# A change to a kernel

A Trainium2 kernel in Tile. Each change is traced through the code before it is run; then its result is given, and at the end why.

## The inputs

From the reference program:

~~~python
D_MODEL = 2048
BATCH = 1
SEQ = 256
DEPTH = 1
D_MIX = D_MODEL
ATTN_WIDTH = D_MIX // 2
HGRN_WIDTH = D_MIX - ATTN_WIDTH
ATTN_HEAD_DIM = 128
N_ATTN_HEADS = ATTN_WIDTH // ATTN_HEAD_DIM
HGRN_HEAD_DIM = 128
N_HGRN_HEADS = HGRN_WIDTH // HGRN_HEAD_DIM
IN_COLS = 3 * ATTN_WIDTH + 4 * HGRN_WIDTH
MOBA_BLOCK = 256
MOBA_TOPK = 3
MOBA_Q_BLOCK = 64
HGRN_CHUNK = 64
N_GROUPS = 4
EXPERTS_PER_GROUP = 4
N_EXPERTS = N_GROUPS * EXPERTS_PER_GROUP
TOPK_IN_GROUP = 2
D_EXPERT = D_MODEL // 2
RMS_EPS = 1e-6
kernel_name = "hymba_moba_hgrn2_hmoe_block"
_drawn_inputs = setup_inputs
def setup_inputs(seed: int = 0) -> dict:
    key = jax.random.key(seed)
    ks = jax.random.split(key, 16)
    f32 = jnp.float32
    def nrm(k, shape, scale):
        return jax.random.normal(k, shape, f32) * scale
    return {
        "x": nrm(ks[0], (BATCH, SEQ, D_MODEL), 1.0),
        "norm_mix_g": 1.0 + nrm(ks[1], (DEPTH, D_MODEL), 0.02),
        "w_in": nrm(ks[2], (DEPTH, D_MODEL, IN_COLS), D_MODEL ** -0.5),
        "hgrn_lb_logits": nrm(ks[3], (DEPTH + 1, HGRN_WIDTH), 0.5),
        "hgrn_out_norm_g": 1.0 + nrm(ks[4], (DEPTH, HGRN_HEAD_DIM), 0.02),
        "w_out": nrm(ks[5], (DEPTH, D_MIX, D_MODEL), D_MIX ** -0.5),
        "norm_ffn_g": 1.0 + nrm(ks[6], (DEPTH, D_MODEL), 0.02),
        "w_group_router": nrm(ks[7], (DEPTH, D_MODEL, N_GROUPS), D_MODEL ** -0.5),
        "b_group_router": nrm(ks[8], (DEPTH, N_GROUPS), 0.01),
        "w_expert_router": nrm(ks[9], (DEPTH, N_GROUPS, D_MODEL, EXPERTS_PER_GROUP), D_MODEL ** -0.5),
        "b_expert_router": nrm(ks[10], (DEPTH, N_GROUPS, EXPERTS_PER_GROUP), 0.01),
        "w_gate": nrm(ks[11], (DEPTH, N_EXPERTS, D_MODEL, D_EXPERT), D_MODEL ** -0.5),
        "w_up": nrm(ks[12], (DEPTH, N_EXPERTS, D_MODEL, D_EXPERT), D_MODEL ** -0.5),
        "w_down": nrm(ks[13], (DEPTH, N_EXPERTS, D_EXPERT, D_MODEL), D_EXPERT ** -0.5),
        "final_norm_g": 1.0 + nrm(ks[14], (D_MODEL,), 0.02),
    }
def setup_inputs(seed=0):
    import zlib
    import numpy as np
    out = dict(_drawn_inputs(seed))
    spreads = {}
    factors = {'hgrn_out_norm_g': 3.393,
     'b_group_router': 6.41,
     'b_expert_router': 21.365,
     'final_norm_g': 7.759,
     'norm_ffn_g': 4.038}
    for name, (base, spread) in spreads.items():
        noise = np.random.default_rng([zlib.crc32(name.encode()), seed]).standard_normal(out[name].shape)
        drawn = base * np.exp(spread * noise) if base else spread * noise
        out[name] = __import__('jax').numpy.asarray(drawn.astype(out[name].dtype))
    for name, factor in factors.items():
        out[name] = (out[name] * factor).astype(out[name].dtype)
    return out
~~~

## The kernel

This version passes the check below. Parts that the changes do not touch are left out, as marked.

~~~python
from collections import deque
from contextlib import ExitStack, nullcontext
import concourse.bass as bass
import concourse.tile as tile
from concourse import mybir
from concourse.bass import ds
from concourse._compat import with_exitstack
F32 = mybir.dt.float32
F32R = mybir.dt.float32r
BF16 = mybir.dt.bfloat16
I32 = mybir.dt.int32
U8 = mybir.dt.uint8
AF = mybir.ActivationFunctionType
ALU = mybir.AluOpType
AX = mybir.AxisListType
PSUM = bass.MemoryType.PSUM
P = 128
T = 256
NT = 2
D = 2048
NC = D // P
H = 8
DH = 128
NG = 4
NE = 16
DE = 1024
CAP = 64
EPS = 1e-6
SCALE = DH ** -0.5
FAR = 1000.0
LEVELS = (1, 2, 4, 8, 16, 32, 64)
# ... lines 32 to 39 left out
):
    nc = tc.nc
    mm = nc.tensor.matmul
    V = nc.vector
    S = nc.scalar
    cst = ctx.enter_context(tc.tile_pool(name="cst", bufs=1, side="left"))
    xpool = ctx.enter_context(tc.tile_pool(name="xpool", bufs=1, side="left"))
    cm = tc.alloc_tile_pool(name="cm", bufs=1, side="right")
    arena = ctx.enter_context(tc.tile_pool(name="arena", bufs=1, side="left"))
    pm = tc.alloc_tile_pool(name="pm", bufs=1, space=PSUM)
    def single(s, shape, dtype=F32, name="ar"):
        return arena.tile(shape, dtype, name=name, tag=f"s{s}")
    def double(d, shape, dtype=F32, name="ar"):
        return arena.tile(shape, dtype, name=name, tag=f"d{d}")
    shared = {k: double(k, [P, 2, 2048], name=f"sh{k}") for k in (1, 2, 3, 8)}
    def half(s):
        if s == 0:
            return single(0, [P, 2048], name="sg")
        return shared[s[0]][:, s[1]]
    def pair(s):
        t = half(s).rearrange("p (a b) -> p a b", a=2)
        return t[:, 0], t[:, 1]
    def pbig():
        return pm.tile([P, 1024], F32, name="pp", tag="pp", bufs=2)
    def psmall():
        return pm.tile([P, 512], F32, name="pw", tag="pw", bufs=3)
# ... lines 66 to 79 left out
    lastraw = None
    def issue_raw(i, hs=None):
        nonlocal lastraw
        if i < len(wseq):
            src, c, k, col = wseq[i]
            w = 2048 // k
            raw = half((8, i % 2)).rearrange("p (k w) -> p k w", k=k)
            for h in hs or ((0, k),):
                lastraw = nc.sync.dma_start(
                    out=raw[:, h[0]:h[1]], in_=src[:, c + h[0]:c + h[1], col:col + w]).ins
            raws[i] = raw
    X = xpool.tile([P, NT, D], F32, name="X")
    xv = x[0].rearrange("(n p) d -> p n d", p=P)
    grow = cm.tile([16, P], F32, name="grow")
    S.dma_start(out=grow, in_=norm_mix_g.rearrange("o (c p) -> (o c) p", p=P))
    rows = cm.tile([32, P], F32, name="rows")
    frow = cst.tile([16, P], F32, name="frow")
    def load_x(a, b):
        nc.sync.dma_start(out=X[:, :, a:b], in_=xv[:, :, a:b])
# ... lines 99 to 102 left out
    def more_raw(a, b):
        nc.sync.dma_start(out=first_raw[:, a:b], in_=src0[:, c0_ + a:c0_ + b, col0_:col0_ + 512])
# ... lines 105 to 111 left out
    S.dma_start(out=rows[0:16], in_=norm_ffn_g.rearrange("o (c p) -> (o c) p", p=P))
    S.dma_start(out=rows[16:32], in_=hgrn_lb_logits.rearrange("a (h p) -> (a h) p", p=P))
    S.dma_start(out=frow, in_=final_norm_g.rearrange("(c p) -> c p", p=P))
    gfe = cst.tile([P, NC], F32, name="gfe")
    ident = cst.tile([P, P], F32, name="ident")
# ... lines 117 to 119 left out
    ones_f = cm.tile([P, 1], F32, name="ones_f")
    nc.gpsimd.memset(ones_f, 1.0)
    masks = {}
    for m in LEVELS[:5]:
        nb = 64 // m
        mf = cm.tile([P, nb, m], F32, name="mf", tag="mf", bufs=2)
# ... lines 126 to 130 left out
        mk = cm.tile([P, nb, m], U8, name=f"mask{m}")
        nc.gpsimd.tensor_copy(mk, mf)
        masks[m] = mk
    dist0 = cm.tile([P, P], F32, name="dist0")
    dist1 = cm.tile([P, T], F32, name="dist1")
# ... lines 136 to 141 left out
    slot = cst.tile([P, P], F32, name="slot")
    nc.gpsimd.iota(slot.rearrange("p (a s) -> p a s", a=2), pattern=[[0, 2], [1, CAP]],
                   base=-int(FAR), channel_multiplier=0, allow_small_or_imprecise_dtypes=True)
    before = cst.tile([P, P], BF16, name="before")
# ... lines 146 to 148 left out
    ones = cst.tile([P, P], BF16, name="ones")
    nc.gpsimd.memset(ones, 1.0)
    fold = cst.tile([P, 20], F32, name="fold")
# ... lines 152 to 155 left out
    trif = cst.tile([P, 4, 4], F32, name="trif")
# ... lines 157 to 159 left out
    tri = cst.tile([P, 4, 4], U8, name="tri")
    nc.gpsimd.tensor_copy(tri, trif)
    ssq = cst.tile([P, NT, 5], F32, name="ssq")
    small8 = cst.tile([P, 8], F32, name="small8")
    rf = small8[:, 0:2]
    nc.gpsimd.memset(rf, 1.0)
    rin = cm.tile([P, NT], F32, name="rin")
    def rstd(dst, src, width):
        V.tensor_scalar(dst, src, 1.0 / width, EPS, ALU.mult, ALU.add)
        V.reciprocal(dst, dst)
        S.activation(dst, dst, AF.Sqrt)
# ... lines 171 to 175 left out
    cols = cst.tile([P, 48], F32, name="cols")
    gmix = cols[:, 0:16]
    gffn = cols[:, 16:32]
    def columns(dst, src, k):
        pc = psmall()
        nc.tensor.transpose(pc[:, :k], src, ident[:k, :k])
        return V.tensor_copy(dst, pc[:, :k])
    wps = psmall()
    def warm(k):
        for i in range(k):
            tc.keep_in_program_order(mm(wps[:, 0:P], ident, ident, start=True, stop=True))
# ... lines 187 to 190 left out
    def step(k=1):
        while k and bgq:
            try:
                next(bgq[0])
                k -= 1
            except StopIteration:
                bgq.popleft()
    def drain():
        while bgq:
            step()
# ... lines 201 to 205 left out
    NEARLY = len(early_loads)
# ... lines 207 to 209 left out
    def source(idx, a, b):
        e, kind, i = pieces[idx]
        if kind < 2:
            return (w_gate, w_up)[kind][0, e].rearrange("(b p q) f -> p b q f", p=P, q=4)[
                :, i, a:b, :]
        return w_down[0, e].rearrange("(z p j) d -> p z j d", p=P, j=4)[
            :, i // 2, i % 2 * 2 + a:i % 2 * 2 + b, :]
# ... lines 217 to 248 left out
    def units():
# ... lines 250 to 253 left out
        for hf in range(2):
# ... lines 255 to 275 left out
            yield t[:, 0], t[:, 1]
    def proj_t(hook=None):
        pp = pbig()
        def put(*a, **kw):
            r = mm(*a, **kw)
            if hook:
                tc.keep_in_program_order(r)
# ... lines 283 to 303 left out
    def proj_n(aTh, aTl, c0=0, c1=NC, w=512):
        pp = pbig().rearrange("p (n f) -> p n f", n=2)[:, :, 0:w]
        c = c0
        while c < c1:
            for hi, lo in units():
# ... lines 309 to 316 left out
                step(4 if w == 256 else 2 if c0 else 1)
        return pp
    def h_chunks(c):
        pt = psmall().rearrange("p (k t) -> p k t", k=2)
        for k in range(2):
            for n in range(NT):
                tr = nc.tensor.transpose(pt[:, k, n * P:(n + 1) * P],
                                         X[:, n, (c + k) * P:(c + k + 1) * P], ident)
                tc.keep_in_program_order(tr)
        for k in range(2):
            dh, dl = hTh[c // 8][:, c % 8 + k], hTl[c // 8][:, c % 8 + k]
            h_last[0] = S.activation(dh, pt[:, k], AF.Copy, scale=gmix[:, c + k:c + k + 1]).ins
            hl = V.scalar_tensor_tensor(dl, pt[:, k], gmix[:, c + k:c + k + 1], dh.bitcast(F32),
                                        ALU.mult, ALU.subtract).ins
        h_made[c // 2] = h_last[0], hl
    rd = cm.tile([P, 2, T], F32, name="rd")
    rB = rd[:, 0]
    dg = rd[:, 1].rearrange("p (n t) -> p n t", n=NT)
    lb = cm.tile([P, H], F32, name="lb")
    lbc = cm.tile([P, H], F32, name="lbc")
    gno = cm.tile([P, DH], F32, name="gno")
    bias = cst.tile([P, 20], F32, name="bias")
    wr = cm.tile([P, NC, 32], F32, name="wr")
    nc.gpsimd.memset(wr, 0.0)
    gfr = cm.tile([P, NC], F32, name="gfr")
    def early():
        for i in range(4):
            for n in range(NT):
                with tc.issue_after(h_last[0]):
                    jk = cst.tile([P, 512], BF16, name="jk", tag="jk", bufs=1)
                    S.activation(jk, X[:, n, i * 512:(i + 1) * 512], AF.Square,
                                 accum_out=ssq[:, n, i:i + 1])
        V.tensor_reduce(rin, ssq[:, :, 0:4], AX.X, ALU.add)
        rstd(rin, rin, D)
        yield
        for n in range(NT):
            V.tensor_scalar(dg[:, n], ident, rin[:, n:n + 1], None, ALU.mult)
        pr_ = psmall()
        mm(pr_[:, :T], ones_f.to_broadcast([P, P]), dg.rearrange("p n t -> p (n t)"), start=True, stop=True)
        V.tensor_copy(rB, pr_[:, :T])
        yield
        columns(cols[:, 16:48], rows, 32)
        lbm = cm.tile([P, H], F32, name="lbm")
        lbe = cm.tile([P, 2, H], F32, name="lbe")
# ... lines 361 to 363 left out
        S.activation(lbe, lbe, AF.Exp)
        V.tensor_tensor(lbm, lbe[:, 0], lbe[:, 1], ALU.add)
        V.reciprocal(lbm, lbm)
        V.tensor_tensor(lb, lbe[:, 0], lbm, ALU.mult)
        V.tensor_scalar(lbc, lb, -1.0, 1.0, ALU.mult, ALU.add)
        yield
    small = deque()
    def later_load(dst, src):
        small.append(lambda: nc.sync.dma_start(out=dst, in_=src))
    later_load(gno, hgrn_out_norm_g[0:1, :].to_broadcast([P, DH]))
    later_load(gfe.rearrange("p (b q) -> p b q", q=4),
# ... lines 375 to 386 left out
    def hgrn(f, k, q, AT, sc, later):
        for h2 in range(2):
            pa = psmall().rearrange("p (a t) -> p a t", a=4)
            for a in range(4):
                h, n = 2 * h2 + a // 2, a % 2
                ts = slice(n * P, (n + 1) * P)
                mm(pa[:, a], k[:, h, ts], q[:, h, ts], start=True, stop=True)
            V.tensor_tensor(AT[:, 2 * h2:2 * h2 + 2].rearrange("p h n t -> p (h n) t"), pa,
                            ident.unsqueeze(1).to_broadcast([P, 4, P]), ALU.mult)
        V.tensor_tensor(q, q, f, ALU.mult)
        yield
        G = f
        go = 0
        for m in LEVELS:
            pa = psmall().rearrange("p (a j) -> p a j", a=8)
            for h in range(4):
                for n in range(NT):
                    ts = slice(n * P, (n + 1) * P)
                    if m < 32:
                        mm(pa[:, 2 * h + n], k[:, h, ts],
                           q[:, h, ts].rearrange("p (b z m) -> p b z m", z=2, m=m)[:, :, 1],
                           start=True, stop=True)
                    else:
                        for s in range(0, P, 2 * m):
                            c = n * P + s
                            mm(pa[s:s + m, 2 * h + n, 0:m], k[:, h, c:c + m],
                               q[:, h, c + m:c + 2 * m], start=True, stop=True)
            nbt = T // (2 * m)
            Gp = G.rearrange("p h (b z) -> p (h b) z", z=2)
# ... lines 416 to 421 left out
            if m < 64:
# ... lines 423 to 426 left out
                G = G2
            if m < 32:
                V.copy_predicated(
                    AT.rearrange("p h n (b z m) -> p (h n) b z m", z=2, m=m)[:, :, :, 1],
                    masks[m].unsqueeze(1).to_broadcast([P, 8, 64 // m, m]),
                    pa.rearrange("p a (b m) -> p a b m", m=m))
            else:
                for s in range(0, P, 2 * m):
                    V.tensor_copy(AT.rearrange("p h n t -> p (h n) t")[s:s + m, :, s + m:s + 2 * m],
# ... lines 436 to 439 left out
        for h in range(4):
            mm(pa[:, h], k[:, h, 0:P], q[:, h, P:T], start=True, stop=True)
        S.activation(off, pa, AF.Copy)
        yield
        while "vv" not in later:
# ... lines 445 to 447 left out
        os_ = cm.tile([P, NT, 4], F32, name="os", tag="os", bufs=2)
        for n in range(NT):
            po = psmall().rearrange("p (h e) -> p h e", h=4)
            for h in range(4):
                hs = slice(h * DH, (h + 1) * DH)
                mm(po[:, h], AT[:, h, n], vv[:, n, hs], start=True, stop=n == 0)
                if n == 1:
                    mm(po[:, h], off[:, h], vv[:, 0, hs], start=False, stop=True)
            S.activation(o[:, n], po, AF.Copy)
            for h in range(4):
                jk = cm.tile([P, DH], BF16, name="jko", tag="jko", bufs=2)
                S.activation(jk, po[:, h], AF.Square, accum_out=os_[:, n, h:h + 1])
            yield
        rstd(os_, os_, DH)
        for n in range(NT):
            for h in range(4):
# ... lines 464 to 467 left out
    def gate_out(g, sg, later):
# ... lines 469 to 471 left out
        for h2 in range(2):
            pt = psmall().rearrange("p (h t) -> p h t", h=2)
            for k in range(2):
                for n in range(NT):
                    nc.tensor.transpose(pt[:, k, n * P:(n + 1) * P], og[:, n, 2 * h2 + k], ident)
            cs = slice(4 * g + 2 * h2, 4 * g + 2 * h2 + 2)
            S.activation(oTh[1][:, cs], pt, AF.Copy)
            V.tensor_tensor(oTl[1][:, cs], pt, oTh[1][:, cs].bitcast(F32), ALU.subtract)
            yield
    def attention(g, qT, kT, s1, sc, later):
# ... lines 482 to 484 left out
        for h in range(4):
            mm(pa[:, h], qT[:, h, 0:P], kT[:, h, 0:P], start=True, stop=True)
        for h in range(4):
            V.scalar_tensor_tensor(s0[:, h], dist0, slopes[h], pa[:, h], ALU.mult, ALU.add)
        yield
        for h2 in range(2):
            pa = psmall().rearrange("p (h t) -> p h t", h=2)
            for k in range(2):
                h = 2 * h2 + k
                mm(pa[:, k], qT[:, h, P:T], kT[:, h], start=True, stop=True)
            for k in range(2):
                h = 2 * h2 + k
                V.scalar_tensor_tensor(s1[:, h], dist1, slopes[h], pa[:, k], ALU.mult, ALU.add)
            yield
        mx = cm.tile([P, 8], F32, name="mx", tag="mx", bufs=2)
        sm = cm.tile([P, 8], F32, name="sm", tag="sm", bufs=2)
        V.tensor_reduce(mx[:, 0:4], s0, AX.X, ALU.max)
        V.tensor_reduce(mx[:, 4:8], s1, AX.X, ALU.max)
        V.tensor_scalar(mx, mx, -SCALE, None, ALU.mult)
        for n, s in ((0, s0), (1, s1)):
            for h in range(4):
                i = 4 * n + h
                S.activation(s[:, h], s[:, h], AF.Exp, bias=mx[:, i:i + 1], scale=SCALE,
                             accum_out=sm[:, i:i + 1])
        yield
        V.reciprocal(sm, sm)
        for n, s in ((0, s0), (1, s1)):
            for h in range(4):
                i = 4 * n + h
                V.tensor_scalar(s[:, h], s[:, h], sm[:, i:i + 1], None, ALU.mult)
        yield
        while "vA" not in later:
            yield
        vA = later["vA"]
        for h2 in range(2):
            po = psmall().rearrange("p (h t) -> p h t", h=2)
            for k in range(2):
                h = 2 * h2 + k
                pT = sc[:, 512 + 384 * h:896 + 384 * h].rearrange("p (b t) -> p b t", b=3)
                pa = psmall().rearrange("p (b t) -> p b t", b=4)
                nc.tensor.transpose(pa[:, 0], s0[:, h], ident)
                nc.tensor.transpose(pa[:, 1], s1[:, h, 0:P], ident)
                nc.tensor.transpose(pa[:, 2], s1[:, h, P:T], ident)
                S.activation(pT, pa[:, 0:3], AF.Copy)
                yield
                hs = slice(h * DH, (h + 1) * DH)
                mm(po[:, k], vA[:, 0, hs], pT[:, 0:2].rearrange("p b t -> p (b t)"),
                   start=k == 0, stop=False, skip_group_check=True)
                mm(po[:, k, P:T], vA[:, 1, hs], pT[:, 2], start=False, stop=k == 1,
                   skip_group_check=True)
            cs = slice(4 * g + 2 * h2, 4 * g + 2 * h2 + 2)
            S.activation(oTh[0][:, cs], po, AF.Copy)
            V.tensor_tensor(oTl[0][:, cs], po, oTh[0][:, cs].bitcast(F32), ALU.subtract)
            yield
    def heads(t):
        return t.rearrange("p (h t) -> p h t", h=4)
    def tiles(t):
        return t.rearrange("p (n f) -> p n f", n=NT)
    def att_block(g, a, hook=None):
        later = {}
        kT, qT = map(heads, pair(a[0]))
# ... lines 546 to 553 left out
        V.tensor_tensor(qT, ps, rBh, ALU.mult)
        bgq.append(attention(g, qT, kT, s1, half(a[2]), later))
        ps = proj_n(hTh, hTl)
        for n in range(NT):
            S.activation(vA[:, n], ps[:, n], AF.Copy, scale=rin[:, n:n + 1])
        later["vA"] = vA
    def rec_block(g, a):
# ... lines 561 to 565 left out
        for h in range(4):
            hh = 4 * g + h
            V.tensor_scalar(f[:, h], f[:, h], lbc[:, hh:hh + 1], lb[:, hh:hh + 1],
                            ALU.mult, ALU.add)
        V.tensor_scalar(k, f, -1.0, 1.0, ALU.mult, ALU.add)
        ps = proj_t()
        q, qs = map(heads, pair(a[1]))
# ... lines 573 to 576 left out
        AT = AT.rearrange("p (h n t) -> p h n t", h=4, n=NT)
        vv = tiles(vv)
        o, sg = pair(a[3])
        later["o_"] = o.rearrange("p (n h e) -> p n h e", n=NT, h=4)
        bgq.append(hgrn(f, k, q, AT, half(a[4]), later))
        ps = proj_n(hTh, hTl)
        for n in range(NT):
            S.activation(vv[:, n], ps[:, n], AF.Copy, scale=rin[:, n:n + 1])
        later["vv"] = vv
        ps = proj_n(hTh, hTl)
        sg = tiles(sg)
        for n in range(NT):
            S.activation(sg[:, n], ps[:, n], AF.Sigmoid, scale=rin[:, n:n + 1])
            V.scalar_tensor_tensor(sg[:, n], ps[:, n], rin[:, n:n + 1], sg[:, n],
                                   ALU.mult, ALU.mult)
# ... lines 592 to 597 left out
    pl = pm.tile([64, T], F32, name="pl")
    x2 = X
    def mmo(*a, **k):
        tc.keep_in_program_order(mm(*a, **k))
    def transpose(dst, src):
        tc.keep_in_program_order(nc.tensor.transpose(dst, src, ident))
    plt = [None]
    sq4 = small8[:, 4:6]
    def out_block(b, col, w, pp, last):
        bs = slice(col, col + w)
        for n in range(NT):
            V.tensor_tensor(x2[:, n, bs], x2[:, n, bs], pp[:, n], ALU.add)
            if last:
                jk = cst.tile([P, 512], BF16, name="jk", tag="jk", bufs=1)
                S.activation(jk[:, 0:w], x2[:, n, bs], AF.Square, accum_out=ssq[:, n, b:b + 1])
        yield
        if not last:
            return
        k = w // P
        for j in range(0, k, 2):
            xT = xTs[xi[0] % 2]
            xi[0] += 1
            xj = x2[:, :, bs].rearrange("p n (q j) -> p n j q", j=k)
            if b == 4:
                for n in range(NT):
# ... lines 623 to 626 left out
                for n in range(NT):
                    for i in range(2):
                        mmo(plt[0][:, n], xT[:, i, n * P:(n + 1) * P],
                            wr[:, col // P + j + i, 0:20], start=False, stop=i == 1,
                            skip_group_check=True)
                return
            pt = psmall().rearrange("p (j t) -> p j t", j=2)
            for i in range(2):
                for n in range(NT):
                    nc.tensor.transpose(pt[:, i, n * P:(n + 1) * P], xj[:, n, j + i], ident)
            V.tensor_copy(xT, pt)
            yield
# ... lines 639 to 642 left out
        if b == 3:
            V.tensor_reduce(sq4, ssq[:, :, 0:4], AX.X, ALU.add)
            V.tensor_scalar(sq4, sq4, EPS * D, None, ALU.add)
            lt = dist1[0:64]
            V.tensor_copy(lt, pl)
            plt[0] = psmall()[:, :40].rearrange("p (n e) -> p n e", n=NT)
            for n in range(NT):
                mm(plt[0][:, n], lt[:, n * P:(n + 1) * P], fold[0:64], start=n == 0, stop=False,
                   skip_group_check=True)
            yield
    xTs = [cm.tile([P, 2, T], F32, name="xT"), rd]
    xi = [0]
    for hf, blocks in ((0, half0), (1, half1)):
        for b, (col, w) in enumerate(blocks):
            pp = proj_n(oTh, oTl, 8 * hf, 8 * hf + 8, w)
            bgq.append(out_block(b, col, w, pp, hf == 1))
        if hf == 0:
            tc.keep_in_program_order(S.activation(rf[:, 0:1], rf[:, 0:1], AF.Sqrt))
    drain()
    while nxt < NEARLY:
        load()
    busy = pbig()
    def keep_busy(k, ps, lhs, rhs):
        for i in range(k):
            mmo(ps[0:lhs.shape[1], 0:P], lhs, rhs, start=True, stop=True)
    keep_busy(3, busy, ident, ident)
    r2 = small8[:, 2:4]
    V.tensor_tensor(r2, sq4, ssq[:, :, 4], ALU.add)
    V.reciprocal(r2, r2)
    S.activation(r2, r2, AF.Sqrt, scale=float(D))
    Z = cst.tile([P, 5, NT, 4], F32, name="Z")
    for n in range(NT):
        V.scalar_tensor_tensor(Z[:, :, n], plt[0][:, n].rearrange("p (g e) -> p g e", g=5),
                               r2[:, n:n + 1], bias.rearrange("p (g e) -> p g e", g=5),
                               ALU.mult, ALU.add)
    Zf = Z.rearrange("p g n e -> p (g n) e")
    ma = cst.tile([P, 10], F32, name="ma")
    vm = cst.tile([P, 10], F32, name="vm")
    tmp = cst.tile([P, 10, 4], F32, name="tmp")
    rank = cst.tile([P, 10, 4], F32, name="rank")
    M2 = cst.tile([P, 8, 4], F32, name="M2")
    E2 = cst.tile([P, 8, 4], F32, name="E2")
    G1 = cst.tile([P, 8], F32, name="G1")
    G1n = G1.rearrange("p (g n) -> p n g", n=NT)
    keep_busy(6, busy, Z.rearrange("p g n e -> p (g n e)"), ident)
    wins = dist1[:, 0:160].rearrange("p (a b c) -> p a b c", a=10, b=4)
    ties = xTs[0].rearrange("p j t -> p (j t)")[:, 0:160].rearrange("p (a b c) -> p a b c", a=10, b=4)
# ... lines 690 to 692 left out
    V.copy_predicated(wins, tri.unsqueeze(1).to_broadcast([P, 10, 4, 4]), ties)
    V.tensor_reduce(rank, wins, AX.X, ALU.add)
    V.tensor_scalar(G1n, rank[:, 8:10], 0.0, None, ALU.is_equal)
    gm = G1.rearrange("p (g n) -> p g n", n=NT).unsqueeze(3).to_broadcast([P, 4, NT, 4])
    selb = cst.tile([P, 4, NT, 4], BF16, name="selb")
    V.scalar_tensor_tensor(selb.rearrange("p g n e -> p (g n) e"), rank[:, 0:8], 2.0,
                           G1.unsqueeze(2).to_broadcast([P, 8, 4]), ALU.is_lt, ALU.mult)
    pr = psmall()[:, :48].rearrange("p (a g e) -> p a g e", a=3, g=4)
    mmo(pr[:, 0], before, selb[:, :, 0], start=True, stop=True)
    mmo(pr[:, 1], ones, selb[:, :, 0], start=True, stop=False)
    mmo(pr[:, 1], before, selb[:, :, 1], start=False, stop=True)
    mmo(pr[:, 2], ones, selb[:, :, 0], start=True, stop=False)
    mmo(pr[:, 2], ones, selb[:, :, 1], start=False, stop=True)
    keep_busy(3, busy, ident, ident)
    rk = cst.tile([P, NT, 4, 4], F32, name="rk")
    for n in range(NT):
        V.scalar_tensor_tensor(rk[:, n], selb[:, :, n], -FAR, pr[:, n], ALU.mult, ALU.add)
    rk4 = rk
    rk = rk.rearrange("p n g e -> p n (g e)")
    cmax = cst.tile([P, 1], F32, name="cmax")
    gs = small8[:, 4:6]
    fac = cst.tile([P, 8], F32, name="fac")
    comb = cst.tile([P, 4, NT, 4], F32, name="comb")
    over = cst.tile([P, NT, 4, 4], F32, name="over")
    cmaxi = cst.tile([1, 1], I32, name="cmaxi")
    def cmax_of_ranks():
        with tc.issue_after(pg_last[0]):
            V.tensor_reduce(cmax, prc, AX.X, ALU.max)
            V.tensor_copy(cmaxi, cmax[:1])
    def weights_of_routes():
        V.tensor_reduce(ma, Zf, AX.X, ALU.max)
        V.tensor_scalar(M2, rank[:, 0:8], 2.0, None, ALU.is_lt)
        V.tensor_tensor(Zf, Zf, ma.unsqueeze(2).to_broadcast([P, 10, 4]), ALU.subtract)
        S.activation(Zf, Zf, AF.Exp)
        V.tensor_tensor(E2, Zf[:, 0:8], M2, ALU.mult)
        V.tensor_reduce(fac, E2, AX.X, ALU.add)
        V.reciprocal(fac, fac)
        V.tensor_reduce(gs, Zf[:, 8:10], AX.X, ALU.add)
        V.reciprocal(gs, gs)
        V.tensor_tensor(tmp[:, 8:10], Zf[:, 8:10], G1n, ALU.mult)
        V.tensor_reduce(vm[:, 8:10], tmp[:, 8:10], AX.X, ALU.max)
        V.tensor_tensor(gs, gs, vm[:, 8:10], ALU.mult)
        facv = fac.rearrange("p (g n) -> p g n", g=4)
# ... lines 736 to 741 left out
    prc = tmp.rearrange("p a e -> p (a e)")[:, 0:16]
    S.activation(prc, pr[:, 2].rearrange("p g e -> p (g e)"), AF.Copy)
    cm.release()
    pm.release()
    mp = tc.alloc_tile_pool(name="mp", bufs=1, side="right")
    pq = tc.alloc_tile_pool(name="pq", bufs=1, space=PSUM)
    def advance():
        if nxt < len(loads):
            load()
    def piece(e, kind, i):
        return loaded.pop((e * 3 + kind) * 4 + i)
    def pscr():
        return pq.tile([P, 512], F32, name="pt", tag="pt", bufs=2)
    def ptwo(name):
        return pq.tile([P, 2, 512], F32, name=name, tag="two", bufs=2)
    pg_last = [None]
    xg_made = []
    def gather_matrix(e):
        pg = mp.tile([P, NT, CAP], F32, name="pg")
        for n in range(NT):
            pg_last[0] = V.tensor_scalar(pg[:, n], slot[:, :CAP], rk[:, n, e:e + 1],
                                         r2[:, n:n + 1], ALU.is_equal, ALU.mult).ins
        return pg
    def gather(pg):
        xn = mp.tile([P, 2, 512], F32, name="xn")
        for j in range(2):
            ps = pscr()
            for n in range(NT):
                for z in range(2):
                    b = 2 * j + z
                    mmo(ps[64 * z:64 * z + 64], pg[:, n], x2[:, n, b * 512:(b + 1) * 512],
                        start=n == 0, stop=n == 1)
            S.activation(xn[:, j], ps, AF.Copy)
        return xn
    def turn(xn):
        xg = mp.tile([P, NC, CAP], F32, name="xg")
        for j in range(2):
            pt = pscr().rearrange("p (q z s) -> p q z s", q=4, z=2)
            xq = xn[:, j].rearrange("s (p q) -> s q p", q=4)
            for q in range(4):
                transpose(pt[:, q].rearrange("p z s -> p (z s)"), xq[:, q])
            for z in range(2):
                c0 = (2 * j + z) * 4
                V.tensor_tensor(xg[:, c0:c0 + 4], pt[:, :, z],
                                gfe[:, c0:c0 + 4].unsqueeze(2).to_broadcast([P, 4, CAP]),
                                ALU.mult)
        return xg
    def gather_turned(xg, pg, b, q0, q1, pt):
        xb = x2[:, :, b * 512:(b + 1) * 512].rearrange("t n (p q) -> t n q p", q=4)
        for q in range(q0, q1):
            for n in range(NT):
                mmo(pt[:, q], xb[:, n, q], pg[:, n], start=n == 0, stop=n == 1)
        if q1 == 4:
            xg_made.append(V.tensor_tensor(
                xg[:, 4 * b:4 * b + 4], pt,
                gfe[:, 4 * b:4 * b + 4].unsqueeze(2).to_broadcast([P, 4, CAP]), ALU.mult).ins)
    def scatter_matrix(e):
        pcm = mp.tile([P, NT, P], F32, name="pcm")
        for n in range(NT):
            V.tensor_scalar(pcm[:, n], slot, rk[:, n, e:e + 1], comb[:, e // 4, n, e % 4:e % 4 + 1],
                            ALU.is_equal, ALU.mult)
        pt = pscr().rearrange("p (n s) -> p n s", n=4)
        for n in range(NT):
            transpose(pt[:, n], pcm[:, n])
        pT = mp.tile([P, NT, P], F32, name="pT")
        V.tensor_copy(pT, pt[:, 0:2])
        return pT
    acc = [None, None]
    def scatter(e, pT, osb):
        for j in range(2):
            for n in range(NT):
                ps = ptwo("psc")
                for z in range(2):
                    lo = 64 * z
                    mmo(ps[:, z], pT[lo:lo + 64, n], osb[lo:lo + 64, j], start=True, stop=True)
                bs = slice(j * 1024, (j + 1) * 1024)
                V.tensor_tensor(acc[n][:, bs], x2[:, n, bs] if e == 0 else acc[n][:, bs],
                                ps.rearrange("p z f -> p (z f)"), ALU.add)
    def stream(ps, xg, e, kind):
        for i in range(4):
            for h, wt in enumerate(piece(e, kind, i)):
                for k in range(2):
                    c = 4 * i + 2 * h + k
                    for z in range(2):
                        o = k * 1024 + z * 512
                        mmo(ps[64 * z:64 * z + 64], xg[:, c], wt[:, o:o + 512],
                            start=c == 0, stop=c == NC - 1)
                if (e, kind, i) == (0, 0, 0):
# ... lines 830 to 832 left out
            yield i
    out_v = out[0].rearrange("(n p) d -> p n d", p=P)
    fs = cst.tile([P, NT, 4], F32, name="fs")
    def final_gain():
        gf = single(1, [P, D], name="gf")
        for q in range(4):
            ps = pscr().rearrange("p (c f) -> p c f", c=4)
            for c in range(4):
                mmo(ps[:, c], ident[0:16, 4 * q + c:4 * q + c + 1].to_broadcast([16, P]), frow,
                   start=True, stop=True)
            S.activation(gf[:, q * 512:(q + 1) * 512], ps.rearrange("p c f -> p (c f)"), AF.Copy)
        return gf
    pg = gather_matrix(0)
    cmax_of_ranks()
    xg = mp.tile([P, NC, CAP], F32, name="xg")
    def pturn():
        return pscr()[:, 0:256].rearrange("p (q s) -> p q s", q=4)
    gather_turned(xg, pg, 0, 0, 4, pturn())
    pt1 = pturn()
    gather_turned(xg, pg, 1, 0, 2, pt1)
    pend = None
    work = None
    for e in range(NE):
        ga = pq.tile([P, 512], F32, name="ga")
        up = pq.tile([P, 512], F32, name="up")
        for i in stream(ga, xg, e, 0):
            if e == 0 and i == 0:
                gather_turned(xg, pg, 1, 2, 4, pt1)
                gather_turned(xg, pg, 2, 0, 4, pturn())
                with tc.issue_after(xg_made[0]):
                    weights_of_routes()
            if e == 0 and i == 1:
                gather_turned(xg, pg, 3, 0, 4, pturn())
            if i == 0 and pend is not None:
                if e == 1:
                    acc[1] = single(0, [P, D], name="acc1")
                scatter(*pend)
            if i == 2 and e == 6:
                gf = final_gain()
        for i in stream(up, xg, e, 1):
            if i == 1:
                pT = scatter_matrix(e)
                pg = gather_matrix(e + 1) if e + 1 < NE else None
        if e == 0:
            rest = double(6, [P, 2, D], name="rest")
            acc[0] = rest[:, 0]
            work = rest[:, 1]
            osb = work[:, 0:1024].rearrange("p (j f) -> p j f", j=2)
            hid = work[:, 1024:1536]
            hT = work[:, 1536:2048].rearrange("p (j s) -> p j s", j=4)
        silu = S.activation(hid, ga, AF.Silu).ins
        if e == NE - 1:
            with tc.issue_after(silu):
                S.activation(rf[:, 0:1], rf[:, 0:1], AF.Sqrt)
        V.tensor_tensor(hid, hid, up, ALU.mult)
        if 0 < e < NE - 1:
            xn = gather(pg)
        pt = pscr().rearrange("p (j s) -> p j s", j=4)
        for j in range(4):
            transpose(pt[:, j], hid.rearrange("s (p j) -> s j p", j=4)[:, j])
        V.tensor_copy(hT, pt)
        if 0 < e < NE - 1:
            xg = turn(xn)
        pd = ptwo("pd")
        if e < NE - 1:
            for i in range(4):
                for h, wt in enumerate(piece(e, 2, i)):
                    z, j = i // 2, i % 2 * 2 + h
                    for blk in range(4):
                        lo = 64 * (blk % 2)
                        mmo(pd[lo:lo + 64, blk // 2], hT[:, j, z * 64:z * 64 + 64],
                            wt[:, blk * 512:(blk + 1) * 512], start=i + h == 0, stop=i + h == 4)
                if (e, i) != (0, 3):
                    advance()
            S.activation(osb, pd, AF.Copy)
            pend = (e, pT, osb)
        if e == 0:
            xg = turn(gather(pg))
    osl = osb.rearrange("p j (k f) -> p (j k) f", k=2)
    yt = double(late_loads[-9][1], [P, NT, D], name="y")
    y = [yt[:, n] for n in range(NT)]
    def spread(b):
        bs = slice(b * 512, (b + 1) * 512)
        pz = ptwo("pz")
        for n in range(NT):
            for z in range(2):
                mmo(pz[:, z, n * 256:(n + 1) * 256], pT[64 * z:64 * z + 64, n],
                    osl[64 * z:64 * z + 64, b], start=True, stop=True)
        for n in range(NT):
            V.tensor_tensor(acc[n][:, bs].rearrange("p (z f) -> p z f", z=2),
                            acc[n][:, bs].rearrange("p (z f) -> p z f", z=2),
                            pz[:, :, n * 256:(n + 1) * 256], ALU.add)
        for n in range(NT):
            jk = cst.tile([P, 512], BF16, name="jk", tag="jk", bufs=1)
            S.activation(jk, acc[n][:, bs], AF.Square, accum_out=fs[:, n, b:b + 1])
            (V if b == 3 else nc.gpsimd).tensor_tensor(y[n][:, bs], acc[n][:, bs], gf[:, bs],
                                                       ALU.mult)
    for b in range(4):
        for hf, wt in enumerate(piece(NE - 1, 2, b)):
            wt = wt.rearrange("p (c f) -> p c f", c=4)
            for j in range(4):
                for z in range(2):
                    mmo(pd[64 * z:64 * z + 64, b % 2, 0:256], hT[:, j, hf * 64:hf * 64 + 64],
                        wt[:, j, z * 256:(z + 1) * 256], start=hf == 0 and j == 0,
                        stop=hf == 1 and j == 3)
            if hf == 0 and b > 0:
                spread(b - 1)
        S.activation(osl[:, b], pd[:, b % 2, 0:256], AF.Copy)
    spread(3)
    V.tensor_reduce(rf, fs, AX.X, ALU.add)
    rstd(rf, rf, D)
    for hf in range(2):
        hs = slice(hf * 1024, (hf + 1) * 1024)
        V.tensor_scalar(y[0][:, hs], y[0][:, hs], rf[:, 0:1], None, ALU.mult)
        S.activation(y[1][:, hs], y[1][:, hs], AF.Copy, scale=rf[:, 1:2])
        for n in range(NT):
            nc.sync.dma_start(out=out_v[:, n, hs], in_=y[n][:, hs])
    pq.release()
    mp.release()
    overv = over.rearrange("p n g e -> p n (g e)")
    nover = nc.values_load(cmaxi[:1, :1], min_val=0, max_val=T)
    with tc.If(nover > CAP):
        with tc.tile_pool(name="ovp", bufs=1, space=PSUM) as ovp:
            free = [d for d in ring if d != late_loads[-9][1]]
            h2 = double(free.pop(), [P, NC, T], name="h2T")
            oc = small8[:, 6:8]
            xss = double(free.pop(), [P, NT, D], name="xs")
            for n in range(NT):
                xs = xss[:, n]
                V.tensor_scalar(xs, x2[:, n], r2[:, n:n + 1], None, ALU.mult)
                for c in range(NC):
                    pt = ovp.tile([P, P], F32, name="pt", tag="pt", bufs=2)
                    nc.tensor.transpose(pt, xs[:, c * P:(c + 1) * P], ident)
                    V.tensor_scalar(h2[:, c, n * P:(n + 1) * P], pt,
                                    gffn[:, c:c + 1], None, ALU.mult)
            hb = double(free.pop(), [P, 2, 2048], name="hb")
            hTo = hb[:, 0].rearrange("p (c t) -> p c t", c=8)
            hd = hb[:, 1, 0:1024].rearrange("p (n f) -> p n f", n=NT)
            wtt = [double(free.pop(), [P, 2, 4, 512], name="wto") for _ in range(2)]
            wts = [wtt[i // 2][:, i % 2] for i in range(4)]
            yot = double(free.pop(), [P, NT, D], name="yo")
            yo = [yot[:, n] for n in range(NT)]
            with tc.For_i(0, NE, 1) as e:
                wi = 0
                def rows4(src, c, c0):
                    nonlocal wi
                    wt = wts[wi % 4]
                    wi += 1
                    nc.sync.dma_start(out=wt, in_=src[0, ds(e, 1), c * P:(c + 4) * P,
                                                      c0:c0 + 512].rearrange(
                        "o (c p) f -> p (o c) f", p=P))
                    return wt
                V.tensor_copy(oc, overv[:, :, ds(e, 1)].rearrange("p n o -> p (n o)"))
                for fb in range(2):
                    for kind, src in ((0, w_gate), (1, w_up)):
                        ps = ovp.tile([P, NT, 512], F32, name="ps", tag="ps", bufs=2)
                        for c in range(0, NC, 4):
                            wt = rows4(src, c, fb * 512)
                            for k in range(4):
                                for n in range(NT):
                                    mm(ps[:, n], h2[:, c + k, n * P:(n + 1) * P],
                                       wt[:, k], start=c + k == 0, stop=c + k == NC - 1)
                        if kind == 0:
                            S.activation(hd, ps, AF.Silu)
                        else:
                            V.tensor_tensor(hd, hd, ps, ALU.mult)
                    for j in range(4):
                        for n in range(NT):
                            pt = ovp.tile([P, P], F32, name="pt", tag="pt", bufs=2)
                            nc.tensor.transpose(pt, hd[:, n, j * P:(j + 1) * P], ident)
                            V.tensor_copy(hTo[:, 4 * fb + j, n * P:(n + 1) * P], pt)
                for b in range(4):
                    ps = ovp.tile([P, NT, 512], F32, name="ps", tag="ps", bufs=2)
# ... lines 1006 to 1011 left out
                    for n in range(NT):
                        bs = slice(b * 512, (b + 1) * 512)
                        V.scalar_tensor_tensor(acc[n][:, bs], ps[:, n], oc[:, n:n + 1],
                                               acc[n][:, bs], ALU.mult, ALU.add)
            for n in range(NT):
                S.activation(yo[n], acc[n], AF.Square, accum_out=rf[:, n:n + 1])
                rstd(rf[:, n:n + 1], rf[:, n:n + 1], D)
                V.scalar_tensor_tensor(yo[n], acc[n], rf[:, n:n + 1], gf, ALU.mult, ALU.mult)
                nc.sync.dma_start(out=out_v[:, n], in_=yo[n])
_INS = ['x', 'norm_mix_g', 'w_in', 'hgrn_lb_logits', 'hgrn_out_norm_g', 'w_out', 'norm_ffn_g',
        'w_group_router', 'b_group_router', 'w_expert_router', 'b_expert_router',
        'w_gate', 'w_up', 'w_down', 'final_norm_g']
_OUTS = [((1, 256, 2048), 'float32')]
def kernel(**inputs):
# ... lines 1026 to 1029 left out
    from concourse.bass_utils import run_bass_kernel_spmd as _run
    nc = _bacc.Bacc("TRN2", target_bir_lowering=False, num_devices=1)
    arrays, args = {}, []
    for name in _INS:
        a = _np.ascontiguousarray(inputs[name])
        arrays[f"in_{name}_dram"] = a
        args.append(nc.dram_tensor(f"in_{name}_dram", a.shape, _mybir.dt.from_np(a.dtype),
                                   kind="ExternalInput").ap())
    for i, (shape, dtype) in enumerate(_OUTS):
        dt = _mybir.dt.from_np(_np.dtype(dtype))
        args.append(nc.dram_tensor(f"out_{i}_dram", shape, dt, kind="ExternalOutput").ap())
# ... lines 1041 to 1043 left out
    got = tuple(r.results[0][f"out_{i}_dram"] for i in range(len(_OUTS)))
    return got[0]
~~~

## The check

Each version is built for the chip and then run in the instruction-level simulator with its race detector on. The run must end, and the outputs must be finite and agree with the reference within bounds. A version can fail by a data race, a semaphore race, a deadlock, NaN or inf, wrong values, a read of memory that it has not written, or a refusal by the build. The simulator fills memory that was never written with NaN and refuses most reads of bytes that still belong to an earlier tile. Tile gives a tile its slot at its first write; tiles of one tag take their slots in the order in which the code first writes them, while other ready work may be reordered; a deadlock over slots is found when the kernel is built. The race detector takes semaphore waits and drains, with what follows from them, as order. Queue order serves between TensorE's matmuls and transposes, except in the row-tile case below; on another engine it does not order a compute instruction's write after an earlier compute instruction's read, whatever the distance. It also counts as data races, when nothing orders them, two engines on one PSUM bank and 32-partition quadrant, reads included; two matmuls from different row tiles of one tiling mode into one bank and quadrant; and two Pool instructions in which different Q7 cores both read or both write the same 16 partitions, the cores being counted from each operand's start partition. A wait on an engine's compute instruction covers its earlier compute instructions. Most reads of SBUF or PSUM bytes last written under another tensor's name are refused, padding included.

## Change 1, to the kernel above

~~~diff
--- before.py
+++ after.py
@@ -893,8 +893,8 @@
         V.tensor_copy(hT, pt)
         if 0 < e < NE - 1:
             xg = turn(xn)
-        pd = ptwo("pd")
         if e < NE - 1:
+            pd = ptwo("pd")
             for i in range(4):
                 for h, wt in enumerate(piece(e, 2, i)):
                     z, j = i // 2, i % 2 * 2 + h
@@ -911,42 +911,76 @@
     osl = osb.rearrange("p j (k f) -> p (j k) f", k=2)
     yt = double(late_loads[-9][1], [P, NT, D], name="y")
     y = [yt[:, n] for n in range(NT)]
+    part = [pscr().rearrange("p (n f) -> p n f", n=NT) for z in range(2)]
+    for z in range(2):
+        for n in range(NT):
+            lo = 1536 + z * 256
+            mmo(part[z][:, n], ident, acc[n][:, lo:lo + 256], start=n == 0, stop=False,
+                skip_group_check=True)
+    def halves(t, b):
+        return t[:, b * 512:(b + 1) * 512].rearrange("p (z f) -> p z f", z=2)
     def spread(b):
         bs = slice(b * 512, (b + 1) * 512)
+        if b == 3:
+            for n in range(NT):
+                for z in range(2):
+                    mmo(part[z][:, n], pT[64 * z:64 * z + 64, n], osl[64 * z:64 * z + 64, b],
+                        start=False, stop=n == 1, skip_group_check=True)
+            return
         pz = ptwo("pz")
         for n in range(NT):
             for z in range(2):
                 mmo(pz[:, z, n * 256:(n + 1) * 256], pT[64 * z:64 * z + 64, n],
                     osl[64 * z:64 * z + 64, b], start=True, stop=True)
         for n in range(NT):
-            V.tensor_tensor(acc[n][:, bs].rearrange("p (z f) -> p z f", z=2),
-                            acc[n][:, bs].rearrange("p (z f) -> p z f", z=2),
+            V.tensor_tensor(halves(acc[n], b), halves(acc[n], b),
                             pz[:, :, n * 256:(n + 1) * 256], ALU.add)
         for n in range(NT):
             jk = cst.tile([P, 512], BF16, name="jk", tag="jk", bufs=1)
             S.activation(jk, acc[n][:, bs], AF.Square, accum_out=fs[:, n, b:b + 1])
-            (V if b == 3 else nc.gpsimd).tensor_tensor(y[n][:, bs], acc[n][:, bs], gf[:, bs],
-                                                       ALU.mult)
+            nc.gpsimd.tensor_tensor(y[n][:, bs], acc[n][:, bs], gf[:, bs], ALU.mult)
     for b in range(4):
+        po = pq.tile([P, 512], F32, name="up" if b % 2 else "ga")[:, 0:256]
         for hf, wt in enumerate(piece(NE - 1, 2, b)):
             wt = wt.rearrange("p (c f) -> p c f", c=4)
             for j in range(4):
                 for z in range(2):
-                    mmo(pd[64 * z:64 * z + 64, b % 2, 0:256], hT[:, j, hf * 64:hf * 64 + 64],
+                    mmo(po[64 * z:64 * z + 64], hT[:, j, hf * 64:hf * 64 + 64],
                         wt[:, j, z * 256:(z + 1) * 256], start=hf == 0 and j == 0,
                         stop=hf == 1 and j == 3)
             if hf == 0 and b > 0:
                 spread(b - 1)
-        S.activation(osl[:, b], pd[:, b % 2, 0:256], AF.Copy)
+        S.activation(osl[:, b], po, AF.Copy)
+    rs = small8[:, 6:8]
+    V.tensor_reduce(rf, fs[:, :, 0:3], AX.X, ALU.add)
+    V.tensor_scalar(rf, rf, EPS * D, None, ALU.add)
     spread(3)
-    V.tensor_reduce(rf, fs, AX.X, ALU.add)
-    rstd(rf, rf, D)
-    for hf in range(2):
-        hs = slice(hf * 1024, (hf + 1) * 1024)
-        V.tensor_scalar(y[0][:, hs], y[0][:, hs], rf[:, 0:1], None, ALU.mult)
-        S.activation(y[1][:, hs], y[1][:, hs], AF.Copy, scale=rf[:, 1:2])
-        for n in range(NT):
-            nc.sync.dma_start(out=out_v[:, n, hs], in_=y[n][:, hs])
+    jk = cst.tile([P, 512], BF16, name="jk", tag="jk", bufs=1)
+    low = [a[:, 1536:1792] for a in acc], [a[:, 1536:1792] for a in y]
+    high = [a[:, 1792:2048] for a in acc], [a[:, 1792:2048] for a in y]
+    for n in range(NT):
+        S.activation(jk[:, 0:256], part[0][:, n], AF.Square, accum_out=fs[:, n, 3:4])
+    for n in range(NT):
+        V.tensor_copy(high[0][n], part[1][:, n])
+        V.scalar_tensor_tensor(high[1][n], part[1][:, n], 1.0, high[0][n], ALU.mult, ALU.mult,
+                               accum_out=rs[:, n:n + 1])
+    V.tensor_tensor(rf, rf, rs, ALU.add)
+    V.tensor_tensor(rf, rf, fs[:, :, 3], ALU.add)
+    V.reciprocal(rf, rf)
+    S.activation(rf, rf, AF.Sqrt, scale=float(D))
+    V.tensor_scalar(y[0][:, 0:1024], y[0][:, 0:1024], rf[:, 0:1], None, ALU.mult)
+    nc.sync.dma_start(out=out_v[:, 0, 0:1024], in_=y[0][:, 0:1024])
+    S.activation(y[1][:, 0:1024], y[1][:, 0:1024], AF.Copy, scale=rf[:, 1:2])
+    S.dma_start(out=out_v[:, 1, 0:1024], in_=y[1][:, 0:1024])
+    V.tensor_scalar(y[0][:, 1024:1536], y[0][:, 1024:1536], rf[:, 0:1], None, ALU.mult)
+    S.activation(y[1][:, 1024:1536], y[1][:, 1024:1536], AF.Copy, scale=rf[:, 1:2])
+    for n in range(NT):
+        for z, half in enumerate((low, high)):
+            V.scalar_tensor_tensor(half[1][n], part[z][:, n], rf[:, n:n + 1],
+                                   gf[:, 1536 + 256 * z:1792 + 256 * z], ALU.mult, ALU.mult)
+        (nc.sync, S)[n].dma_start(out=out_v[:, n, 1024:], in_=y[n][:, 1024:])
+    for n in range(NT):
+        V.tensor_copy(low[0][n], part[0][:, n])
     pq.release()
     mp.release()
     overv = over.rearrange("p n g e -> p n (g e)")
~~~

### Trace

1. Hunks in order.
- Hunk 1: `pd = ptwo("pd")` moves under `if e < NE - 1`. Tag "two" (bufs 2, two banks each).
- Hunk 2a: `part`, two tiles of tag "pt" (bufs 2, one bank each), viewed [P, 2, 256], seeded by identity matmuls from `acc[n][:, 1536:2048]`.
- Hunk 2b: `spread(3)` accumulates into `part`. The `y` product for b < 3 is always on GpSimd.
- Hunk 2c: the last down projection writes `po`, new tiles named "ga" or "up", columns 0:256.
- Hunk 2d: the final norm is rebuilt from `fs[:, :, 0:3]`, `fs[:, :, 3]` and `rs = small8[:, 6:8]`. Output DMAs go on the SP and ACT queues. `part` is copied back to `acc`.

2. PSUM space and slots. Pool `pq`: pt 2 banks, two 4 banks, ga 1, up 1, total 8. `po` is named "up" or "ga", the names of the existing tiles, so if the name is the tag no bank is added.
- `po` b=0 takes the ga slot after `S.activation(hid, ga, AF.Silu)` of e=15. b=1 takes the up slot after `V.tensor_tensor(hid, hid, up, ...)`. b=2 and b=3 follow `S.activation(osl[:, b], po, AF.Copy)` of b=0 and b=1.
- That copy of b=0 depends on matmuls of b=0, which precede b=2 in TensorE order. No cycle.
- `part[0]` and `part[1]` take both pt slots. The earlier pt tiles of e=15 come from `scatter_matrix(15)` and the `hid` transposes. Their last readers are `V.tensor_copy(pT, pt[:, 0:2])` and `V.tensor_copy(hT, pt)`, neither depending on `part`. No `pscr()` call follows before `pq.release()`.
- Tag two: `pd` of e=14, released by `S.activation(osb, pd, AF.Copy)`, then four `psc` in e=15 and `pz` for b=0,1,2, each released by a VectorE add. The old unused-until-late `pd` is gone. No deadlock over slots.

3. Does the seed read a finished `acc`? `scatter(*pend)` for e=14 runs at i == 0 of e=15's gate stream and adds into all of `acc[n]`. The seeds come later in code and read columns 1536:1792 (z=0) and 1792:2048 (z=1). `spread(0..2)` writes only columns 0:1536. Operands: `ident` [128,128] fp32 stationary, 256 moving columns, output 256 fp32 inside one bank. Legal.

4. Written-bits in `part[z]`. The Trainium skill, "PSUM — Partial Sum Buffer", says a first matmul clears the bits of the whole bank on the quadrants it writes, and a later one without the flag overwrites where the bit is clear and adds where it is set.
- n=0, `start=True`: clears the bank on all four quadrants, writes columns 0:256, sets those bits.
- n=1, `start=False`: columns 256:512 are clear, so it overwrites and sets.
- z=1 is another tile, another bank, so its start leaves `part[0]` alone.
- Starts in between go to `po` (ga, up banks) and `pz` (two banks).
- `spread(3)`, `start=False`: all bits set, so each of the four matmuls adds. `part[z][:, n]` = acc plus expert 15's share.

5. Row tiles. `spread(3)` issues (n0,z0), (n0,z1), (n1,z0), (n1,z1). z=0 reads partitions 0:64 and writes `part[0]`. z=1 reads partitions 64:128 and writes `part[1]`. Each bank sees a single row tile of the 64-row mode. The seeds use 128 rows, another tiling mode, and Tile orders TensorE writes of one tile in the queue. No row-tile conflict.

6. Column mapping. The old code added `pz[:, z, n*256:(n+1)*256]` to `acc[n][:, bs]` half z. For b=3, z=0 is 1536:1792 and z=1 is 1792:2048. `lo = 1536 + z * 256`, `low`, `high` and `gf[:, 1536 + 256 * z:1792 + 256 * z]` all agree.

7. `po` groups. For each b, hf=0, j=0: z=0 starts on partitions 0:64, z=1 starts on 64:128, different quadrants, so neither clears the other. Eight matmuls per z accumulate, stop at hf=1, j=3. `spread(b - 1)` in the middle starts only in `pz`. The copy reads [128, 256], all written. `osl[:, 3]` is work columns 768:1024.

8. Sum of squares. `fs[:, n, 0:3]` is written by `spread(0..2)`, the last inside b=3, hf=0, before `V.tensor_reduce(rf, fs[:, :, 0:3], ...)`. `rf` = S0+S1+S2 + EPS·D. `fs[:, n, 3]` is the square sum of `part[0][:, n]`. `rs[:, n]` is the accumulated (part·1.0)·high, with `high[0][n]` a copy of `part[1][:, n]`, so a square sum. Then reciprocal and `Sqrt` with scale D give sqrt(D/(S+EPS·D)) = 1/sqrt(S/D+EPS), equal to `rstd`.

9. The new `scalar_tensor_tensor` with `accum_out`. One PSUM input, one SBUF input, immediate scalar: the same skill page allows one PSUM tensor input on VectorE. Does the accumulator add, and does it start from zero per instruction? The Trainium skill, "VectorE: DVE Perf Modes", describes an op with accumulator output as a main instruction plus an accumulator read, and does not say which reduction this builder selects. The output is fp32, so a low-precision check has no ground. `rs` needs no earlier writer if the accumulator read overwrites it. This stays an open risk with no printed fault. The ScalarE squares write bf16 `jk` with fp32 `accum_out`, a fresh output each.

10. PSUM bank sharing by two engines. `part[0]` is read by ScalarE (squares), later by VectorE (final product, copy to `low[0]`).
- The final product needs `rf`, which follows `S.activation(rf, rf, AF.Sqrt)`, itself after both squares through `fs[:, :, 3]`. Ordered by data.
- `V.tensor_copy(low[0][n], part[0][:, n])` has no data link to the squares. Tile serialises two engines on one bank within a tile, so the copy stays behind the squares.
- `part[1]` is read by VectorE only after TensorE.
- `high[0]` and `low[0]` overwrite `acc` bytes that the seeds read. Tile tracks that write after read, and the data chain through `spread(3)` covers it as well.
- The two squares both write `jk[:, 0:256]`, one tile, a tracked write after write.

11. Coverage of `y`. GpSimd writes 0:1536 for both n. Consecutive GpSimd instructions use all 128 partitions from partition 0 in every operand, so cores line up. `high[1]` first holds junk squares, then the final product. `low[1]` is written by the final product. Scaling covers 0:1024 and 1024:1536 once for each n. DMAs read 0:1024 and 1024:2048 after these writes, to disjoint DRAM ranges. An ACT-issued fp32 copy is a legal plain DMA.

12. Overflow branch. `b_expert_router` and `b_group_router` are scaled up, so more than 64 tokens on one expert is likely and the branch runs. It adds into `acc[n]` over all columns. Columns 1536:1792 are restored by the last loop, 1792:2048 by `high[0]`, both including expert 15. `oc` reuses `small8[:, 6:8]` and is written before it is read. The loop variable `half` shadows the function of that name, and no printed line after it calls `half`. `load` is partly left out.

13. Weighing. No printed line yields a certain fault. The riskiest new accesses are the long-open accumulation in `part`, closed by `start=n == 0` with one bank per z, and the `accum_out=rs` instruction, whose reduction is builder behaviour. The forecast is a pass.

Verdict before the run: it passes the check (chance of passing: 77 in 100).

### Result

The version passed the check.

## Why change 1 passed

A near version failed with a data race:

~~~text
PsumBankConflict: PSUM bank conflict (core 0): PE WRITE(pt_7045) and the earlier PE WRITE(pt_7045) both use PSUM bank 1, partitions 0-31, and nothing orders them: the earlier instruction is PE instruction #4998 and engine PE is only synchronized with PE instructions through #4996. PSUM collision: two Tensor Engine matmuls from different row tiles (stationary operands at SBUF partitions 64 and 0, tiling mode 64x128) write the same PSUM bank quadrant (partitions 0-127 and 0-127) without ordering. The PE array runs different row tiles of one tiling mode concurrently; on trn2 this is NRT error 1004 (PSUM_COLLISION) at 4 or more fp32 columns per matmul and silently wrong sums at 1-2 columns.
[cut]
~~~

From that version to this one (the hunks that bear on the fault; 2 others are left out):

~~~diff
--- before.py
+++ after.py
@@ -912,7 +912,10 @@
     yt = double(late_loads[-9][1], [P, NT, D], name="y")
     y = [yt[:, n] for n in range(NT)]
-    part = [pscr(), pscr()]
-    for n in range(NT):
-        mmo(part[n], ident, acc[n][:, 1536:2048], start=True, stop=False, skip_group_check=True)
+    part = [pscr().rearrange("p (n f) -> p n f", n=NT) for z in range(2)]
+    for z in range(2):
+        for n in range(NT):
+            lo = 1536 + z * 256
+            mmo(part[z][:, n], ident, acc[n][:, lo:lo + 256], start=n == 0, stop=False,
+                skip_group_check=True)
     def halves(t, b):
         return t[:, b * 512:(b + 1) * 512].rearrange("p (z f) -> p z f", z=2)
@@ -920,8 +923,8 @@
         bs = slice(b * 512, (b + 1) * 512)
         if b == 3:
-            for i in range(4):
-                n, z = (i + i // 2) % 2, i % 2
-                mmo(part[n][:, z * 256:(z + 1) * 256], pT[64 * z:64 * z + 64, n],
-                    osl[64 * z:64 * z + 64, b], start=False, stop=i > 1, skip_group_check=True)
+            for n in range(NT):
+                for z in range(2):
+                    mmo(part[z][:, n], pT[64 * z:64 * z + 64, n], osl[64 * z:64 * z + 64, b],
+                        start=False, stop=n == 1, skip_group_check=True)
             return
         pz = ptwo("pz")
~~~

The tightest spot is `spread(3)`, where matmuls from two row tiles accumulate into `part`. In `mmo(part[z][:, n], pT[64 * z:64 * z + 64, n], ...)` the index `z` picks both the row tile (partitions 0:64 or 64:128) and the PSUM tile, so each bank is written by one row tile of the 64-row mode.

The near version indexed by `n`: `part[n][:, z * 256:(z + 1) * 256]`. For i = 0..3 its pairs (n, z) are (0,0), (1,1), (1,0), (0,1), so `part[1]` is written from partition 64 and then at once from partition 0, and `part[0]` from 0 and later from 64. The message reports PE writes on `pt_7045`, bank 1, with stationary operands at partitions 64 and 0; which tile that is, it does not say.

The rule comes from the message and from the Trainium skill, "PSUM — Partial Sum Buffer", which agree: different row tiles of one tiling mode cannot use one bank and quadrant at the same time, disjoint columns or not, and software must order them. The original kernel was protected by `pz[:, z, ...]`, one bank per `z`.

The new layout needs two seeds per bank; `start=n == 0` keeps the second from clearing the first's written-bits. The chip: not run.

The trace in hindsight. Step 5 decided it: each bank of `part` sees one row tile, the exact point on which the near version failed. Step 4 closed the two-seed accumulation. 

The pass settles step 2's assumption that the names "ga" and "up" reuse the existing banks, with all 8 already taken. It answers step 9's doubt whether `accum_out=rs[:, n:n + 1]` gives a fresh sum only in the simulator, and only if the overflow branch did not run: that branch computes `rf` anew from `acc` and writes all of `out_v` again. Step 12's "likely and the branch runs" was a guess; the result does not show whether the overflow branch ran, so the copies back into `low[0]` and `high[0]` as inputs to that branch remain checked by reading alone.

To carry over. When a change redirects matmuls whose operands start at different partitions (0 and 64 here) into new PSUM tiles, list the bank, quadrant, row tile and tiling mode of each matmul and check that no bank quadrant is written from different row tiles of one tiling mode without a wait or an explicit drain; separate columns do not help.
